# A change to a kernel

A Trainium2 kernel in Tile for eight cores. Each change is traced through the code before it is run; then its result is given, and at the end why.

## The inputs

From the reference program:

~~~python
D_MODEL = 1024
BATCH = 1
SEQ = 512
DEPTH = 2
N_HEADS = 16
HEAD_DIM = D_MODEL // N_HEADS
Q_BLOCK = 128
POOL_WINDOWS = (2, 4, 8, 16)
N_POOL_GROUPS = len(POOL_WINDOWS)
POOL_CH = D_MODEL // N_POOL_GROUPS
N_EXPERTS = 32
N_EXPERT_GROUPS = 4
EXPERTS_PER_GROUP = N_EXPERTS // N_EXPERT_GROUPS
TOPK_GROUPS = 1
TOP_K = 2
D_FF_EXPERT = D_MODEL // 2
EXPERT_BLOCK = 256
N_MIXERS = 2
N_ATTN = (DEPTH + 1) // 2
N_POOL = DEPTH // 2
RMS_EPS = 1e-6
kernel_name = "fox_pool_interleaved_grouped_moe_adaln"
_drawn_inputs = setup_float32
def setup_float32(seed: int = 0) -> dict:
    key = jax.random.key(0)
    ks = jax.random.split(key, 20)
    D, H, E, Fd = D_MODEL, N_HEADS, N_EXPERTS, D_FF_EXPERT
    nrm = lambda k, shape, s: jax.random.normal(k, shape, jnp.float32) * s
    return {
        "x": nrm(ks[0], (BATCH, SEQ, D), 1.0),
        "c": nrm(ks[1], (BATCH, D), 1.0),
        "norm_mix_g": 1.0 + nrm(ks[2], (DEPTH, D), 0.05),
        "norm_ffn_g": 1.0 + nrm(ks[3], (DEPTH, D), 0.05),
        "ada_w": nrm(ks[4], (DEPTH, D, 6 * D), 0.5 * D ** -0.5),
        "ada_b": nrm(ks[5], (DEPTH, 6 * D), 0.01),
        "attn_w_in": nrm(ks[6], (N_ATTN, D, 3 * D + H), D ** -0.5),
        "attn_f_bias": 2.0 + nrm(ks[7], (N_ATTN, H), 0.5),
        "attn_w_o": nrm(ks[8], (N_ATTN, D, D), D ** -0.5),
        "pool_w": nrm(ks[9], (N_POOL, N_POOL_GROUPS, POOL_CH, POOL_CH), POOL_CH ** -0.5),
        "pool_scale": 0.5 + nrm(ks[10], (N_POOL, D), 0.1),
        "router_w": nrm(ks[11], (D, E), D ** -0.5),
        "router_bias": nrm(ks[12], (E,), 0.01),
        "exp_w1": nrm(ks[13], (DEPTH, E, D, Fd), D ** -0.5),
        "exp_w3": nrm(ks[14], (DEPTH, E, D, Fd), D ** -0.5),
        "exp_w2": nrm(ks[15], (DEPTH, E, Fd, D), Fd ** -0.5),
        "norm_final_g": 1.0 + nrm(ks[16], (D,), 0.05),
    }
def setup_float32(seed=0):
    import zlib
    import numpy as np
    out = dict(_drawn_inputs(seed))
    spreads = {}
    factors = {}
    for name, (base, spread) in spreads.items():
        noise = np.random.default_rng([zlib.crc32(name.encode()), seed]).standard_normal(out[name].shape)
        drawn = base * np.exp(spread * noise) if base else spread * noise
        out[name] = __import__('jax').numpy.asarray(drawn.astype(out[name].dtype))
    for name, factor in factors.items():
        out[name] = (out[name] * factor).astype(out[name].dtype)
    return out
def setup_inputs():
    return {k: jnp.asarray(v).astype(jnp.bfloat16) for k, v in setup_float32(0).items()}
~~~

## The kernel

This version passes the check below. Parts that the changes do not touch are left out, as marked.

~~~python
import concourse.bass as bass
import concourse.tile as tile
from concourse import mybir
from concourse.masks import make_identity
from concourse.kernels.custom_comms.mesh import tile_mesh_allgather_device, tile_mesh_alltoall_device
BF = mybir.dt.bfloat16
F32 = mybir.dt.float32
F16 = mybir.dt.float16
ALU = mybir.AluOpType
ACT = mybir.ActivationFunctionType
AX = mybir.AxisListType
G8 = [list(range(8))]
CORES = ("core_a", "core_b", "hbm")
EPS = 1e-6
NB = 5
BW = 64
NSLOT = NB * BW
VS = 512
def input_shard_spec():
    return {"ada_w": (None, None, CORES), "ada_b": (None, CORES)}
def kernel(tc, ins, outs):
    nc = tc.nc
# ... lines 23 to 29 left out
    ):
        att_cm = tc.sbuf_pool(name="att", bufs=1)
        at = att_cm.__enter__()
        def bank(shape, dt=F32):
            return pp.tile(shape, dt, name="b", tag="b")
        mm = nc.tensor.matmul
# ... lines 36 to 38 left out
        FBE = (mybir.EngineType.PE, mybir.EngineType.Activation, mybir.EngineType.DVE, mybir.EngineType.Pool)
        x = ins["x"]
        DEP = mybir.DependencyInfo(mybir.DependencyClass.Sync, mybir.DependencyReason.DATA)
        hist = []
        def load(o, i, depth=0, after=None):
            d = nc.sync.dma_start(out=o, in_=i).ins
            if depth and len(hist) >= depth:
                tc.add_manual_dep(d, hist[-depth].name, DEP, reason="queue depth")
            if after is not None:
                tc.add_manual_dep(d, after.ins.name, DEP, reason="after")
            hist.append(d)
        vec = at.tile([52, 128], BF, name="vec")
        xh = at.tile([128, 4, 1024], F16, name="xh", tag="A8")
        xt = xh[:].bitcast(BF)
        ada = [at.tile([128, 8, 768], BF, name="ada0", tag="ada")]
# ... lines 54 to 56 left out
        load(vec[40:52, :], ins["ada_b"].rearrange("l (c p) -> (l c) p", p=128))
        def load_ada(l, **kw):
            for i in range(4):
                load(ada[l][:, 2 * i:2 * i + 2, :], ins["ada_w"][l, 256 * i:256 * i + 256, :].rearrange("(k p) n -> p k n", p=128), **kw)
# ... lines 61 to 63 left out
        hw = at.tile([128, 7168], F16, name="hw", tag="C16")
# ... lines 65 to 67 left out
        wf = at.tile([128, 8, 2], BF, name="wf")
        load(wf[:], wi[0, :, bass.ds(pid_s * 2 + 3072, 2)].rearrange("(k p) n -> p k n", p=128))
        fb = ap.tile([2, 1], BF, name="fb")
# ... lines 71 to 73 left out
        rw = ap.tile([128, 8, 32], BF, name="rw")
# ... lines 75 to 77 left out
        xo = ap.tile([128, 512], BF, name="xo")
        rbb = ap.tile([128, 32], BF, name="rbb")
        psb = ap.tile([128, 512], BF, name="psb")
        fgb = ap.tile([128, 512], BF, name="fgb")
        poolw = ap.tile([128, 4, 2, 256], BF, name="poolw")
        W = {}
        I32 = mybir.dt.int32
        def load_w(l, key, parts, e=None, depth=2):
            e = pid_s + 8 * key if e is None else e
            for i in parts:
                nm, n, f, bufs = (("w1", 8, 512, 5), ("w3", 8, 512, 5), ("w2", 4, 1024, 4))[i]
                t = wp.tile([128, n, f], BF, name=nm, bufs=bufs)
                v = ins["exp_" + nm][l, bass.ds(e, 1), :, :].rearrange("e (k p) n -> p (e k) n", p=128)
                for q in range(2):
                    a, b = q * n // 2, (q + 1) * n // 2
                    load(t[:, a:b, :], v[:, a:b, :], depth=depth)
                W.setdefault((l, key), {})[i] = t
# ... lines 95 to 100 left out
        ada.append(at.tile([128, 8, 768], BF, name="ada1", tag="ada"))
        load_ada(1, depth=3)
        load_w(0, 0, (0, 1, 2), depth=4)
        load_w(0, 1, (0,), depth=3)
        def load_rest():
            for i in range(4):
                load(wo[:, 2 * i:2 * i + 2, :], wov[:, 2 * i:2 * i + 2, :], depth=2)
            load(poolw[:], ins["pool_w"][0].rearrange("g (k p) n -> p g k n", p=128), depth=2)
            load_w(0, 1, (1, 2))
            for j in range(2, 4):
                load_w(0, j, (0, 1, 2))
        idb = cst.tile([128, 128], BF, name="idb")
        make_identity(nc, idb[:])
        idh = cst.tile([128, 128], F16, name="idh")
        nc.vector.tensor_copy(idh[:], idb[:])
        epsc = cst.tile([128, 1], F32, name="epsc")
        nc.vector.memset(epsc[:], EPS)
        GB = at.tile([64, 512], F16, name="GB")
        nc.vector.memset(GB[:], 0.0)
        warm = at.tile([128, 256], BF, name="warm")
        nc.vector.memset(warm[:], 0.0)
        def keep_warm(n):
            p = bank([128, 256])
            for _ in range(2 * n):
                mm(p[:], idb[:], warm[:], start=True, stop=True)
        pv = bank([128, 52], BF)
        nc.tensor.transpose(pv[:], vec[:], idb[0:52, 0:52])
        cols = cst.tile([128, 52], F32, name="cols")
        nc.vector.tensor_copy(cols[:], pv[:])
        cact = cst.tile([128, 8, 2], BF, name="cact")
        nlexp = "natural_log_exp_and_others"
        def sigmoid(dst, src):
            nc.scalar.activation(dst, src, ACT.Exp, scale=-1.0)
            nc.vector.tensor_scalar(dst, dst, 1e37, 1.0, ALU.min, ALU.add)
            nc.vector.reciprocal(dst, dst)
        csg = cst.tile([128, 8], F32, name="csg")
        sigmoid(csg[:], cols[:, 0:8])
        nc.vector.tensor_mul(csg[:], csg[:], cols[:, 0:8])
        nc.vector.tensor_copy(cact[:, :, 0], csg[:])
        nc.vector.tensor_sub(cact[:, :, 1], csg[:], cact[:, :, 0])
        mods = [{}, {}]
        def modvec(l):
            d = mods[l]
            pm = bank([128, 6, 2])
            for k in range(8):
                for j in range(6):
                    mm(pm[:, j, :], ada[l][:, k, j * 128:j * 128 + 128], cact[:, k, :], start=(k == 0 and j == 0), stop=(k == 7 and j == 5))
            m6 = cst.tile([128, 6], F32, name=f"m6_{l}")
            nc.vector.tensor_add(m6[:], pm[:, :, 0], cols[:, 40 + 6 * l:46 + 6 * l])
            d["m6"] = nc.vector.tensor_add(m6[:], m6[:], pm[:, :, 1])
            mall = cst.tile([128, 8, 6], F32, name=f"mall{l}")
            tile_mesh_allgather_device(tc, mall[:], m6[:], "R p f -> S p R f", replica_groups=G8, stream=f"ada{l}")
            mf = mall[:].rearrange("p r j -> p (r j)")
            for nm, gb, o in (("m", 8 + 8 * l, 0), ("f", 24 + 8 * l, 24)):
                gs = cst.tile([128, 8], F32, name=f"gs{nm}{l}")
                nc.vector.scalar_tensor_tensor(gs[:], mf[:, o + 8:o + 16], 1.0, cols[:, gb:gb + 8], ALU.add, ALU.mult)
                d["gs" + nm] = gs
                d["sh" + nm] = mf[:, o:o + 8]
                d["g" + nm] = mf[:, o + 16:o + 24]
        def gates(l, names=("m", "f")):
            d = mods[l]
            for nm in names:
                pg = bank([128, 512])
                for c in range(8):
                    h = c // 4
                    mm(pg[64 * h:64 * h + 64, (c % 4) * 128:(c % 4) * 128 + 128], d["g" + nm][:, c:c + 1].broadcast_to([128, 64]), idf[:], start=True, stop=True)
                gt = cst.tile([128, 512], F32, name=f"gt{nm}{l}")
                if l == 1 and nm == "m":
                    nc.vector.tensor_mul(gt[:], pg[:], psb[:])
                else:
                    nc.scalar.copy(gt[:], pg[:])
                d["gt" + nm] = gt
        keep_warm(16)
        modvec(0)
        ss = cst.tile([128, 4], F32, name="ss")
        rs = cst.tile([128, 4], F32, name="rs")
        with tc.issue_after(mods[0]["m6"].ins):
            for i in range(4):
                jk = at.tile([128, 1024], BF, name="jk", bufs=2)
                if i % 2:
                    nc.vector.scalar_tensor_tensor(jk[:], xt[:, i, :], 1.0, xt[:, i, :], ALU.mult, ALU.mult, accum_out=ss[:, i:i + 1])
                else:
                    nc.scalar.activation(jk[:], xt[:, i, :], ACT.Square, accum_out=ss[:, i:i + 1])
# ... lines 184 to 192 left out
        attw = at.tile([128, 4096], F16, name="attw", tag="A8")
        idf = cst.tile([128, 128], F32, name="idf")
        nc.vector.tensor_copy(idf[:], idb[:])
        pairm = cst.tile([128, 128], F32, name="pairm")
# ... lines 197 to 199 left out
        ones = cst.tile([128, 128], BF, name="ones")
        nc.vector.memset(ones[:], 1.0)
        ones2 = cst.tile([128, 128], BF, name="ones2")
        nc.vector.memset(ones2[:], 0.0)
        nc.vector.memset(ones2[0:64, :], 1.0)
        i0 = cst.tile([128, 64], F16, name="i0")
        nc.vector.memset(i0[:], 0.0)
        nc.vector.tensor_copy(i0[0:64, :], idb[0:64, 0:64])
        maskU = cst.tile([128, 128], BF, name="maskU")
        nc.gpsimd.memset(maskU[:], 0.0)
        nc.gpsimd.affine_select(out=maskU[:], in_=maskU[:], compare_op=ALU.is_ge, fill=-1e30, base=0, pattern=[[-1, 128]], channel_multiplier=1)
        lst = cst.tile([128, 128], BF, name="lst")
# ... lines 212 to 214 left out
        iot = cst.tile([128, NSLOT], F16, name="iot")
        ioti = at.tile([128, 4 * BW], mybir.dt.int32, name="ioti")
        nc.gpsimd.iota(ioti[:], pattern=[[VS, 4], [1, BW]], base=1, channel_multiplier=0)
        nc.vector.tensor_copy(iot[:, 0:4 * BW], ioti[:])
        iov = cst.tile([128, BW], F32, name="iov")
        iof = cst.tile([128, 128], F16, name="iof")
# ... lines 221 to 223 left out
        basep1 = cst.tile([128, 4, 8], F32, name="basep1")
        for g in range(4):
            nc.vector.memset(basep1[:, g, :], float(g * VS + 1))
        tie = cst.tile([128, 4], F32, name="tie")
        jot = cst.tile([128, 4], F32, name="jot")
        jmp = cst.tile([128, 4], F32, name="jmp")
# ... lines 230 to 233 left out
        mgp = cst.tile([128, 4, 9], BF, name="mgp")
        nc.vector.memset(mgp[:], 0.0)
        y2 = cst.tile([128, 1024], F16, name="y2")
        nc.vector.memset(y2[:], 0.0)
        ohT2 = cst.tile([128, 512], F16, name="ohT2")
        nc.vector.memset(ohT2[:], 0.0)
        rst = cst.tile([128, 4, 9], F32, name="rst")
# ... lines 241 to 243 left out
        for h in range(2):
            sh_ = cst.tile([64, 1], F32, name=f"selc{h}")
            nc.vector.tensor_add(sh_[:], idf[0:64, h:h + 1], idf[0:64, 32 + h:33 + h])
            s_ = cst.tile([64, 128], F16, name=f"selh{h}")
            nc.vector.tensor_copy(s_[:], sh_[:].broadcast_to([64, 128]))
            selh.append(s_)
        def router_prep(l):
            d = mods[l]
            d["rwg"] = cst.tile([128, 8, 32], F32, name=f"rwg{l}")
            nc.vector.tensor_tensor(d["rwg"][:], rwf[:], d["gsf"][:].unsqueeze(2).broadcast_to([128, 8, 32]), ALU.mult)
            pw = bank([128, 32])
            for k in range(8):
                mm(pw[:], d["shf"][:, k:k + 1].broadcast_to([128, 128]), rwf[:, k, :], start=(k == 0), stop=(k == 7))
            d["shw"] = cst.tile([128, 32], F32, name=f"shw{l}")
            nc.vector.tensor_copy(d["shw"][:], pw[:])
        for kk in range(4):
            for u in range(2):
                k = 2 * kk + u
                if u == 0:
                    hlast = nc.vector.tensor_scalar(hT[:, k, :], pts[kk][:, u, :], mods[0]["gsm"][:, k:k + 1], mods[0]["shm"][:, k:k + 1], ALU.mult, ALU.add)
                else:
                    nc.scalar.activation(hT[:, k, :], pts[kk][:, u, :], ACT.Identity, bias=mods[0]["shm"][:, k:k + 1], scale=mods[0]["gsm"][:, k:k + 1])
        pf = bank([2, 512])
        pq, pk, pvv = bank([128, 512]), bank([128, 512]), bank([128, 512])
        for k in range(8):
            mm(pf[:], wf[:, k, :], hT[:, k, :], start=(k == 0), stop=(k == 7))
        for j, p in enumerate((pq, pk, pvv)):
            for k in range(8):
                mm(p[:], win[:, k, j, :], hT[:, k, :], start=(k == 0), stop=(k == 7))
        wo = at.tile([128, 8, 1024], BF, name="wo", tag="C16")
        load_rest()
        rwf = cst.tile([128, 8, 32], F32, name="rwf")
        with tc.issue_after(hlast.ins):
            nc.vector.tensor_copy(rwf[:], rw[:])
        with tc.issue_after(hlast.ins):
            nc.vector.memset(attw[:, 0:1024], 0.0)
        fbf = cst.tile([2, 1], F32, name="fbf")
        with tc.issue_after(hlast.ins):
            nc.vector.tensor_copy(fbf[:], fb[:])
        fx = at.tile([2, 512], F32, name="fx", tag="jk", bufs=2)
        fa = at.tile([2, 512], F32, name="fa", tag="jk", bufs=2)
        nc.vector.tensor_scalar(fx[:], pf[:], fbf[:], -1.0, ALU.add, ALU.mult)
        nc.vector.scalar_tensor_tensor(fa[:], fx[:], -1.0, fx[:], ALU.mult, ALU.min)
        nc.scalar.activation(fa[:], fa[:], ACT.Exp)
        nc.scalar.activation(fa[:], fa[:], ACT.Ln, bias=1.0)
        nc.vector.tensor_scalar(fx[:], fx[:], 0.0, None, ALU.max)
        gc = at.tile([2, 512], F32, name="gc")
        glast = nc.vector.tensor_tensor_scan(gc[:], fa[:], fx[:], 0.0, ALU.add, ALU.add)
# ... lines 292 to 304 left out
        V = attw[:, 2048:2560].rearrange("p (a b) -> p a b", a=4)
# ... lines 306 to 312 left out
        def st1(qb, h):
# ... lines 314 to 318 left out
            nm = tp.tile([128, 1], F32, name="nm", bufs=4)
            nc.vector.reduce_max(nm[:], pl[:, 0:nk], axis=AX.X, negate=True)
            P = at.tile([128, 512], F16, name="P", bufs=4)
            sm = tp.tile([128, 1], F32, name="sm", bufs=4)
# ... lines 323 to 326 left out
        def st2(qb, h):
            P = Ps[qb, h]
            ptr = bank([128, 4, 128], F16)
            for kb in range(qb + 1):
                nc.tensor.transpose(ptr[:, kb, :], P[:, kb * 128:(kb + 1) * 128], idh[:])
            PT = at.tile([128, 4, 128], F16, name="PT", bufs=3)
            if h:
                nc.vector.tensor_copy(PT[:, 0:qb + 1, :], ptr[:, 0:qb + 1, :])
            else:
                nc.scalar.copy(PT[:, 0:qb + 1, :], ptr[:, 0:qb + 1, :])
            PTs[qb, h] = PT
        def st3(qb, h):
            for kb in range(qb + 1):
                mm(po[64 * h:64 * h + 64, qb * 128:qb * 128 + 128], V[:, kb, 64 * h:64 * h + 64], PTs[qb, h][:, kb, :], start=(kb == 0), stop=(kb == qb))
        for i in range(len(pairs) + 3):
            if i < len(pairs):
                st1(*pairs[i])
            if 0 <= i - 2 < len(pairs):
                st2(*pairs[i - 2])
            if 0 <= i - 3 < len(pairs):
                st3(*pairs[i - 3])
        oT = attw[:, 2560:3072].rearrange("p (s t) -> p s t", s=8)
        nc.scalar.copy(attw[:, 2560:3072], po[:])
        oR = at.tile([128, 8, 64], F16, name="oR")
        tile_mesh_alltoall_device(tc, oR[:], oT, replica_groups=G8)
        gates(0, ("m",))
        router_prep(0)
        modvec(1)
        xr = ap.tile([128, 512], F32, name="xr")
        py = bank([128, 512])
        for k in range(8):
            for h in range(2):
                mm(py[64 * h:64 * h + 64, :], oR[:, k, :], wo[:, k, 512 * h:512 * h + 512], start=(k == 0), stop=(k == 7))
        nc.vector.tensor_mul(xr[:], py[:], mods[0]["gtm"][:])
        nc.vector.tensor_add(xr[:], xr[:], xo[:])
        att_cm.__exit__(None, None, None)
        mo_cm = tc.sbuf_pool(name="moe", bufs=1)
        mo = mo_cm.__enter__()
        def rstd():
            jk = tp.tile([128, 512], BF, name="jk2")
            s = tp.tile([128, 1], F32, name="s")
            nc.scalar.activation(jk[:], xr[:], ACT.Square, accum_out=s[:])
            p = bank([128, 1])
            mm(p[:], pairm[:], s[:], start=True, stop=True)
            r = tp.tile([128, 1], F32, name="r")
            nc.scalar.activation(r[:], p[:], ACT.Ln, scale=1.0 / 1024, bias=epsc[:])
            nc.scalar.activation(r[:], r[:], ACT.Exp, scale=-0.5)
            return r
        xb = mo.tile([128, 512], F16, name="xb")
        def fallback(l, e, hall, dgg, fk, snd):
            gs, sh = mods[l]["gsf"], mods[l]["shf"]
            wfb = mo.tile([128, 4096], BF, name="wfb", tag="O8")
            fbig = mo.tile([128, 3072], F16, name="fbig", tag="h32")
            ohf = fbig[:, 0:1024].rearrange("p (r n) -> p r n", r=8)
            for r in range(8):
                nc.vector.tensor_scalar(ohf[:, r, :], iof[:], fk[:, r:r + 1], None, ALU.is_equal)
            nc.vector.tensor_scalar(fk[:], fk[:], -128.0, None, ALU.add)
            XF = fbig[:, 1024:2048].rearrange("p (k n) -> p k n", k=8)
            for k in range(8):
                h, c = k // 4, k % 4
                px = bank([128, 128])
                for r in range(8):
                    mm(px[:], hall[64 * h:64 * h + 64, r, c * 128:c * 128 + 128], ohf[64 * h:64 * h + 64, r, :], start=(r == 0), stop=(r == 7))
                nc.vector.tensor_scalar(XF[:, k, :], px[:], gs[:, k:k + 1], sh[:, k:k + 1], ALU.mult, ALU.add)
            oTf = fbig[:, 2048:2560]
            pt2 = bank([128, 512])
            for r in range(8):
                mm(pt2[:, r * 64:r * 64 + 64], ohf[:, r, :], dgg[:, r, :], start=True, stop=True)
            nc.vector.tensor_copy(oTf, pt2[:])
            hf = []
            for nm in ("w1", "w3"):
                nc.gpsimd.dma_start(out=wfb[:].rearrange("p (k n) -> p k n", k=8), in_=ins["exp_" + nm][l, bass.ds(e, 1), :, :].rearrange("e (k p) n -> p (e k) n", p=128))
                pa = bank([128, 4, 128])
                for f in range(4):
                    for k in range(8):
                        mm(pa[:, f, :], wfb[:, k * 512 + f * 128:k * 512 + f * 128 + 128], XF[:, k, :], start=(k == 0), stop=(k == 7))
                hf.append(pa)
            sf = mo.tile([128, 4, 128], F32, name="sf")
            sigmoid(sf[:], hf[0][:])
            nc.vector.tensor_mul(sf[:], sf[:], hf[0][:])
            h16 = fbig[:, 2560:3072].rearrange("p (f n) -> p f n", f=4)
            nc.vector.tensor_mul(h16, sf[:], hf[1][:])
            nc.gpsimd.dma_start(out=wfb[:].rearrange("p (k n) -> p k n", k=4), in_=ins["exp_w2"][l, bass.ds(e, 1), :, :].rearrange("e (k p) n -> p (e k) n", p=128))
            yf = mo.tile([128, 1024], F16, name="yf")
            for h in range(2):
                p2 = bank([128, 512])
                for f in range(4):
                    mm(p2[:], h16[:, f, :], wfb[:, f * 1024 + 512 * h:f * 1024 + 512 * h + 512], start=(f == 0), stop=(f == 3))
                nc.vector.tensor_copy(yf[:, 512 * h:512 * h + 512], p2[:])
            for s in range(8):
                pc = bank([128, 512])
                for h in range(2):
                    mm(pc[64 * h:64 * h + 64, :], oTf[:, s * 64:s * 64 + 64], yf[:, 512 * h:512 * h + 512], start=True, stop=True)
                tf = tp.tile([128, 512], F32, name="t", bufs=1)
                nc.vector.tensor_mul(tf[:], pc[:], mods[l]["gtf"][:])
                sv = snd[:, :, s, :]
                nc.vector.tensor_tensor(sv, sv, tf[:].rearrange("p (q c) -> p q c", q=2), ALU.add)
        def moe(l):
            gs, sh = mods[l]["gsf"], mods[l]["shf"]
            h32 = mo.tile([128, 8, 2, 64], F32, name="h32", tag="h32")
            hall = mo.tile([128, 8, 512], F16, name="hall", tag="H8")
            oh = mo.tile([128, 8, NSLOT], F16, name="oh", tag="O8")
            ohT = mo.tile([128, 2, 512], F16, name="ohT")
            dgg = mo.tile([128, 8, 64], F16, name="dgg")
            XT = mo.tile([128, 8, NSLOT], F16, name="XT", tag="X8")
            pt = bank([128, 4, 128])
            for c in range(4):
                nc.tensor.transpose(pt[:, c, :], xr[:, c * 128:(c + 1) * 128], idf[:])
            r_ = rstd()
            for h in range(2):
                cp = nc.vector.tensor_copy if h else nc.scalar.copy
                cp(h32[:, 4 * h:4 * h + 4, :, :], pt[:, :, 64 * h:64 * h + 64].unsqueeze(2).broadcast_to([128, 4, 2, 64]))
            nc.vector.tensor_scalar(xb[:], xr[:], r_[:], None, ALU.mult)
            tile_mesh_allgather_device(tc, hall[:], xb[:], "R p f -> S p R f", replica_groups=G8, stream="h")
            pr = bank([128, 32])
            for k in range(8):
                last = mm(pr[:], h32[:, k, :, :].rearrange("p a b -> p (a b)"), mods[l]["rwg"][:, k, :], start=(k == 0), stop=(k == 7))
            sc = tp.tile([128, 32], F32, name="sc")
            nc.vector.scalar_tensor_tensor(sc[:], pr[:], r_[:], mods[l]["shw"][:], ALU.mult, ALU.add)
            sigmoid(sc[:], sc[:])
            sel = tp.tile([128, 4, 8], F32, name="sel")
            nc.vector.tensor_add(sel[:].rearrange("p a b -> p (a b)"), sc[:], rbb[:])
            m8 = tp.tile([128, 4, 8], F32, name="m8")
            for g in range(4):
                nc.vector.max(m8[:, g, :], sel[:, g, :])
            gsc = tp.tile([128, 4], F32, name="gsc")
            nc.vector.tensor_add(gsc[:], m8[:, :, 0], m8[:, :, 1])
            gmx = tp.tile([128, 1], F32, name="gmx")
            nc.vector.reduce_max(gmx[:], gsc[:], axis=AX.X)
            gmk = tp.tile([128, 4], F32, name="gmk")
            nc.vector.tensor_scalar(gmk[:], gsc[:], gmx[:], None, ALU.is_ge)
            mk = tp.tile([128, 4, 8], F32, name="mk")
            nc.vector.tensor_tensor(mk[:], sel[:], m8[:, :, 1:2].broadcast_to([128, 4, 8]), ALU.is_ge)
            nc.vector.tensor_tensor(mk[:], mk[:], gmk[:].unsqueeze(2).broadcast_to([128, 4, 8]), ALU.mult)
            gu = tp.tile([128, 8, 4], F32, name="gu")
            gsum = tp.tile([128, 1], F32, name="gsum")
            nc.vector.scalar_tensor_tensor(gu[:].rearrange("p s g -> p g s"), sc[:].rearrange("p (g s) -> p g s", g=4), 1.0, mk[:], ALU.mult, ALU.mult, accum_out=gsum[:])
            grc = tp.tile([128, 8, 4], F32, name="grc")
            tile_mesh_alltoall_device(tc, grc[:], gu[:], replica_groups=G8, stream="g")
            rg = tp.tile([128, 1], F32, name="rg")
            nc.vector.reciprocal(rg[:], gsum[:])
            if l == 0:
                with tc.issue_after(last.ins):
                    gates(0, ("f",))
                    gates(1)
                    router_prep(1)
            f2 = lambda t: t[:].rearrange("p a b -> p (a b)")
            mg = mgp[:, :, 1:9]
            nc.vector.tensor_scalar(mg.rearrange("p g r -> p r g"), grc[:], 0.0, None, ALU.is_gt)
            exc = tp.tile([128, 4, 9], BF, name="exc")
            nc.vector.tensor_tensor_scan(f2(exc), f2(rst), f2(mgp), 0.0, ALU.mult, ALU.add)
            pp9 = bank([128, 4, 9])
            mm(f2(pp9), ones2[:], f2(exc), start=True, stop=False)
            mm(pp9[:, :, 0:8], lst[:], mg, start=False, stop=True)
            ppos = pp9[:, :, 0:8]
            ctb = tp.tile([128, 4], F32, name="ctb")
            nc.vector.tensor_add(ctb[:], pp9[:, :, 8], tie[:])
            cmx = tp.tile([128, 1], F32, name="cmx")
            nc.vector.reduce_max(cmx[:], ctb[:], axis=AX.X)
            am = tp.tile([128, 4], F32, name="am")
            nc.vector.scalar_tensor_tensor(am[:], ctb[:], cmx[:], jmp[:], ALU.is_lt, ALU.mult)
            t1 = tp.tile([128, 4, 8], F32, name="t1")
            nc.vector.scalar_tensor_tensor(t1[:], ppos, float(BW), mg, ALU.is_ge, ALU.mult)
            vm = tp.tile([128, 4, 8], F32, name="vm")
            nc.vector.tensor_add(vm[:], ppos, basep1[:])
            nc.vector.tensor_mul(vm[:], vm[:], mg)
            s1 = tp.tile([128, 4, 8], F32, name="s1")
            nc.vector.tensor_tensor(s1[:], t1[:], am[:].unsqueeze(2).broadcast_to([128, 4, 8]), ALU.mult)
            nc.vector.tensor_add(s1[:], s1[:], vm[:])
            jt = tp.tile([128, 4], F32, name="jt")
            jf = tp.tile([128, 1], F32, name="jf")
            nc.vector.scalar_tensor_tensor(jt[:], am[:], 1.0, jot[:], ALU.is_lt, ALU.mult, accum_out=jf[:])
            jv = tp.tile([128, 1], F32, name="jv")
            nc.vector.tensor_scalar(jv[:], jf[:], float(VS), None, ALU.mult)
            nc.vector.tensor_scalar(iot[:, 4 * BW:], iov[:], jv[:], None, ALU.add)
            sl = tp.tile([128, 8], F32, name="sl")
# ... lines 503 to 505 left out
            gtk = tp.tile([128, 8], F32, name="gtk")
# ... lines 507 to 517 left out
            hd = tp.tile([128, 4], F32, name="hd")
            nc.vector.tensor_scalar(hd[:], am[:], 1.0, float(BW), ALU.is_lt, ALU.mult)
            nc.vector.scalar_tensor_tensor(hd[:], pp9[:, :, 8], float(-BW), hd[:], ALU.add, ALU.subtract)
            ri = tp.tile([128, 1], I32, name="ri")
            rf = tp.tile([128, 1], F32, name="rf")
            nc.vector.tensor_scalar(hd[:], hd[:], 0.0, None, ALU.max)
            nc.vector.tensor_reduce(rf[:], hd[:], axis=AX.X, op=ALU.add)
            nc.vector.tensor_copy(ri[:], rf[:])
            fk = tp.tile([128, 8], F32, name="fk")
            un = tp.tile([128, 4, 8], F32, name="un")
            cap = tp.tile([128, 4], F32, name="cap")
            nc.vector.tensor_scalar(cap[:], am[:], 1.0, float(BW), ALU.is_lt, ALU.mult)
            nc.vector.tensor_scalar(cap[:], cap[:], float(BW), None, ALU.add)
            nc.vector.tensor_tensor(un[:], ppos, cap[:].unsqueeze(2).broadcast_to([128, 4, 8]), ALU.is_ge)
            nc.vector.tensor_mul(un[:], un[:], vm[:])
            nc.vector.tensor_reduce(fk[:], un[:].rearrange("p g r -> p r g"), axis=AX.X, op=ALU.add)
            ji = tp.tile([128, 1], I32, name="ji")
# ... lines 535 to 546 left out
            for kt in range(3):
                pt2 = bank([128, 512])
                for r in range(8):
                    if kt < 2:
                        mm(pt2[:, r * 64:r * 64 + 64], oh[:, r, kt * 128:kt * 128 + 128], dgg[:, r, :], start=True, stop=True)
                    else:
                        mm(pt2[0:64, r * 64:r * 64 + 64], oh[:, r, 256:320], dgg[:, r, :], start=True, stop=True)
                if kt < 2:
                    nc.vector.tensor_copy(ohT[:, kt, :], pt2[:])
                else:
                    nc.vector.tensor_copy(ohT2[0:64, :], pt2[0:64, :])
            yall = mo.tile([128, 2, 1024], F16, name="yall")
            hhs = {}
            def g1(b):
                w1, w3 = (W[l, b if b < 4 else "x"][i] for i in range(2))
                pab = bank([128, 2, 4, BW])
                for q, w in enumerate((w1, w3)):
                    for f in range(4):
                        for k in range(8):
                            mm(pab[:, q, f, :], w[:, k, f * 128:f * 128 + 128], XT[:, k, b * BW:(b + 1) * BW], start=(k == 0), stop=(k == 7))
                sl_ = tp.tile([128, 4, BW], F32, name="silu")
                nc.scalar.activation(sl_[:], pab[:, 0, :, :], ACT.Silu)
                hh = tp.tile([128, 4, BW], F16, name="hh", bufs=3)
                nc.vector.tensor_mul(hh[:], sl_[:], pab[:, 1, :, :])
                hhs[b] = hh
            def g2(b):
                p2 = [bank([128, 512]), bank([128, 512])]
                for h in range(2):
                    for f in range(4):
                        for u in range(2):
                            mm(p2[h][64 * u:64 * u + 64, :], hhs[b + u][:, f, :], W[l, b + u][2][:, f, 512 * h:512 * h + 512], start=(f == 0), stop=(f == 3))
                nc.scalar.copy(yall[:, b // 2, 0:512], p2[0][:])
                nc.vector.tensor_copy(yall[:, b // 2, 512:1024], p2[1][:])
# ... lines 580 to 592 left out
            snd = mo.tile([128, 2, 8, 256], F16, name="snd", tag="X8")
            rcv = mo.tile([128, 2, 8, 256], F16, name="rcv", tag="O8")
# ... lines 595 to 610 left out
            with fits.Else():
                for n in range(4 * VS // 128):
                    fallback(l, pid_a + n * 128 // VS * 8, hall, dgg, fk, snd)
            for q in range(2):
                tile_mesh_alltoall_device(tc, rcv[:, q, :, :], snd[:, q, :, :], replica_groups=G8, stream=f"y{q}")
            for q in range(2):
                pz = bank([128, 256])
                for r in range(8):
                    mm(pz[:], idh[:], rcv[:, q, r, :], start=(r == 0), stop=(r == 7))
                xq = xr[:, 256 * q:256 * q + 256]
                nc.vector.scalar_tensor_tensor(xq, pz[:], rg[:], xq, ALU.mult, ALU.add)
        pid_v = nc.vector.partition_id()
        ci = cst.tile([128, 64], I32, name="ci")
        nc.gpsimd.iota(ci[:], pattern=[[1, 64]], base=1, channel_multiplier=0)
        cf = cst.tile([128, 64], F32, name="cf")
        nc.vector.tensor_copy(cf[:], ci[:])
        flag = cst.tile([128, 8], F32, name="flag")
        nc.vector.memset(flag[:], 1.0)
        nc.vector.memset(flag[:, 0:1], 0.0)
        fl = cst.tile([128, 1], F32, name="fl")
        nc.vector.tensor_copy(fl[:], flag[:, bass.ds(pid_v, 1)])
        nc.vector.tensor_scalar(fl[:], fl[:], 64.0, None, ALU.mult)
        nc.vector.tensor_scalar(cf[:], cf[:], fl[:], None, ALU.add)
        bo = mo.tile([128, 4, 64], F32, name="bo")
        bh = mo.tile([64, 4, 64], F16, name="bh")
        nc.gpsimd.memset(bo[0:64, :, :], 1.0)
        for w in range(4):
            win_ = 2 << w
            b_ = bo[0:64, w, :]
            nc.gpsimd.affine_select(out=b_, in_=b_, compare_op=ALU.is_ge, fill=0.0, base=0, pattern=[[1, 64]], channel_multiplier=-1)
            nc.gpsimd.affine_select(out=b_, in_=b_, compare_op=ALU.is_ge, fill=0.0, base=win_ - 1, pattern=[[-1, 64]], channel_multiplier=1)
            h_ = bh[0:32, w, :]
            nc.vector.memset(h_, 1.0 / win_)
            nc.gpsimd.affine_select(out=h_, in_=h_, compare_op=ALU.is_ge, fill=0.0, base=win_ - 33, pattern=[[-1, 64]], channel_multiplier=1)
        nc.vector.tensor_copy(bh[32:64, :, :], bh[0:32, :, :])
        for w in range(4):
            rcw = tp.tile([64, 64], F32, name="rcw")
            tc.add_manual_dep(nc.vector.tensor_scalar(rcw[:], cf[0:64, :], float(2 << w), None, ALU.min).ins, glast.ins.name, mybir.DependencyInfo(mybir.DependencyClass.NoSync, mybir.DependencyReason.DATA), reason="late")
            nc.vector.reciprocal(rcw[:], rcw[:])
            nc.vector.tensor_mul(bo[0:64, w, :], bo[0:64, w, :], rcw[:])
            nc.vector.tensor_sub(bo[0:64, w, :], bo[0:64, w, :], idf[0:64, 0:64])
        nc.vector.tensor_copy(bo[64:128, :, :], bo[0:64, :, :])
        moe(0)
        r_ = rstd()
        hr = mo.tile([64, 9, 512], F16, name="hr", tag="O8")
        nc.vector.memset(hr[:, 0, :], 0.0)
        tl = mo.tile([64, 512], F16, name="tl")
        nc.scalar.activation(tl[0:32, :], xr[32:64, :], ACT.Copy, scale=r_[32:64, :])
        nc.vector.tensor_scalar(tl[32:64, :], xr[96:128, :], r_[96:128, :], None, ALU.mult)
        tile_mesh_allgather_device(tc, hr[:, 1:9, :], tl[:], "R p f -> S p R f", replica_groups=G8, stream="halo")
        bor = mo.tile([128, 4, 64], F32, name="bor")
        nc.vector.tensor_scalar(bor[:], bo[:], r_[:], None, ALU.mult)
        pq2 = [bank([128, 4, 64]), bank([128, 4, 64])]
        for c in range(4):
            for h in range(2):
                mm(pq2[h][:, c, :], xr[64 * h:64 * h + 64, c * 128:c * 128 + 128], bor[64 * h:64 * h + 64, 2 * h + c // 2, :], start=(c == 0), stop=False)
        hal = mo.tile([64, 512], F16, name="hal")
# ... lines 668 to 671 left out
        pl_ = mo.tile([128, 8, 64], F16, name="pl_")
        for h in range(2):
            nc.vector.tensor_tensor(pl_[:, 4 * h:4 * h + 4, :], pq2[h][:], mods[1]["gsm"][:, 4 * h:4 * h + 4].unsqueeze(2).broadcast_to([128, 4, 64]), ALU.mult)
        pyy = bank([128, 512])
        for g2 in range(2):
            for kk in range(2):
                for h in range(2):
                    g = 2 * h + g2
                    mm(pyy[64 * h:64 * h + 64, 256 * g2:256 * g2 + 256], pl_[:, 2 * g + kk, :], poolw[:, g, kk, :], start=(kk == 0), stop=(kk == 1))
        t = tp.tile([128, 512], F32, name="t", bufs=1)
        nc.vector.tensor_mul(t[:], pyy[:], mods[1]["gtm"][:])
        nc.vector.tensor_add(xr[:], xr[:], t[:])
        moe(1)
        r_ = rstd()
        of = mo.tile([128, 2, 256], BF, name="of")
        ofa = mo.tile([128, 2, 8, 256], BF, name="ofa", tag="O8")
        for q in range(2):
            c = slice(256 * q, 256 * q + 256)
            nc.vector.scalar_tensor_tensor(of[:, q, :], xr[:, c], r_[:], fgb[:, c], ALU.mult, ALU.mult)
            tile_mesh_allgather_device(tc, ofa[:, q, :, :], of[:, q, :], "R p f -> S p R f", replica_groups=G8, stream=f"o{q}")
        for q in range(2):
# ... lines 693 to 698 left out
~~~

## The check

Each version is built for the chip and then run in the instruction-level simulator with its race detector on. The run must end, and the outputs must be finite and agree with the reference within bounds. A version can fail by a data race, a semaphore race, a deadlock, NaN or inf, wrong values, a read of memory that it has not written, or a refusal by the build. The simulator fills memory that was never written with NaN and refuses most reads of bytes that still belong to an earlier tile. Tile gives a tile its slot at its first write; tiles of one tag take their slots in the order in which the code first writes them, while other ready work may be reordered; a deadlock over slots is found when the kernel is built.

## Change 1, to the kernel above

~~~diff
--- before.py
+++ after.py
@@ -139,6 +139,7 @@
         nc.vector.tensor_copy(cact[:, :, 0], csg[:])
         nc.vector.tensor_sub(cact[:, :, 1], csg[:], cact[:, :, 0])
         mods = [{}, {}]
+        GO = {}
         def modvec(l):
             d = mods[l]
             pm = bank([128, 6, 2])
@@ -156,19 +157,21 @@
                 nc.vector.scalar_tensor_tensor(gs[:], mf[:, o + 8:o + 16], 1.0, cols[:, gb:gb + 8], ALU.add, ALU.mult)
                 d["gs" + nm] = gs
                 d["sh" + nm] = mf[:, o:o + 8]
-                d["g" + nm] = mf[:, o + 16:o + 24]
+                GO[nm] = o + 16
+            d["mf"] = mf
         def gates(l, names=("m", "f")):
             d = mods[l]
+            g16 = cst.tile([128, 48], F16, name=f"g16{l}{names[0]}")
+            nc.vector.tensor_copy(g16[:], d["mf"])
             for nm in names:
                 pg = bank([128, 512])
                 for c in range(8):
                     h = c // 4
-                    mm(pg[64 * h:64 * h + 64, (c % 4) * 128:(c % 4) * 128 + 128], d["g" + nm][:, c:c + 1].broadcast_to([128, 64]), idf[:], start=True, stop=True)
+                    mm(pg[64 * h:64 * h + 64, (c % 4) * 128:(c % 4) * 128 + 128], g16[:, GO[nm] + c:GO[nm] + c + 1].broadcast_to([128, 64]), idh[:], start=True, stop=True)
                 gt = cst.tile([128, 512], F32, name=f"gt{nm}{l}")
+                nc.scalar.copy(gt[:], pg[:])
                 if l == 1 and nm == "m":
-                    nc.vector.tensor_mul(gt[:], pg[:], psb[:])
-                else:
-                    nc.scalar.copy(gt[:], pg[:])
+                    nc.gpsimd.tensor_mul(gt[:], gt[:], psb[:])
                 d["gt" + nm] = gt
         keep_warm(16)
         modvec(0)
@@ -247,15 +250,29 @@
             s_ = cst.tile([64, 128], F16, name=f"selh{h}")
             nc.vector.tensor_copy(s_[:], sh_[:].broadcast_to([64, 128]))
             selh.append(s_)
+        def split3(dst, src, shape, nm):
+            t = tp.tile(shape, F32, name="sp" + nm, bufs=1)
+            nc.vector.tensor_copy(dst(0), src)
+            nc.vector.tensor_sub(t[:], src, dst(0))
+            nc.vector.tensor_copy(dst(1), t[:])
+            return nc.vector.tensor_sub(dst(2), t[:], dst(1))
         def router_prep(l):
             d = mods[l]
-            d["rwg"] = cst.tile([128, 8, 32], F32, name=f"rwg{l}")
-            nc.vector.tensor_tensor(d["rwg"][:], rwf[:], d["gsf"][:].unsqueeze(2).broadcast_to([128, 8, 32]), ALU.mult)
-            pw = bank([128, 32])
+            rwg = tp.tile([128, 8, 32], F32, name="rwg", bufs=1)
+            nc.vector.tensor_tensor(rwg[:], rw[:], d["gsf"][:].unsqueeze(2).broadcast_to([128, 8, 32]), ALU.mult)
+            rwb = d["rwb"] = cst.tile([128, 3, 8, 32], BF, name=f"rwb{l}")
+            split3(lambda b: rwb[:, b, :, :], rwg[:], [128, 8, 32], "w")
+            shb = cst.tile([128, 3, 8], BF, name=f"shb{l}")
+            split3(lambda b: shb[:, b, :], d["shf"], [128, 8], "s")
+            pw = bank([32, 3])
             for k in range(8):
-                mm(pw[:], d["shf"][:, k:k + 1].broadcast_to([128, 128]), rwf[:, k, :], start=(k == 0), stop=(k == 7))
+                mm(pw[:], rw[:, k, :], shb[:, :, k], start=(k == 0), stop=(k == 7))
+            shc = cst.tile([32, 1], F32, name=f"shc{l}")
+            nc.vector.tensor_reduce(shc[:], pw[:], axis=AX.X, op=ALU.add)
+            pw2 = bank([128, 32])
+            mm(pw2[:], shc[:].broadcast_to([32, 128]), idf[0:32, 0:32], start=True, stop=True)
             d["shw"] = cst.tile([128, 32], F32, name=f"shw{l}")
-            nc.vector.tensor_copy(d["shw"][:], pw[:])
+            nc.vector.tensor_copy(d["shw"][:], pw2[:])
         for kk in range(4):
             for u in range(2):
                 k = 2 * kk + u
@@ -272,9 +289,6 @@
                 mm(p[:], win[:, k, j, :], hT[:, k, :], start=(k == 0), stop=(k == 7))
         wo = at.tile([128, 8, 1024], BF, name="wo", tag="C16")
         load_rest()
-        rwf = cst.tile([128, 8, 32], F32, name="rwf")
-        with tc.issue_after(hlast.ins):
-            nc.vector.tensor_copy(rwf[:], rw[:])
         with tc.issue_after(hlast.ins):
             nc.vector.memset(attw[:, 0:1024], 0.0)
         fbf = cst.tile([2, 1], F32, name="fbf")
@@ -349,29 +363,34 @@
         nc.scalar.copy(attw[:, 2560:3072], po[:])
         oR = at.tile([128, 8, 64], F16, name="oR")
         tile_mesh_alltoall_device(tc, oR[:], oT, replica_groups=G8)
+        def rstd(src, pool=None, nm="r"):
+            jk = tp.tile([128, 512], BF, name="jk2")
+            s = tp.tile([128, 1], F32, name="s")
+            nc.scalar.activation(jk[:], src[:], ACT.Square, accum_out=s[:])
+            p = bank([128, 1])
+            mm(p[:], pairm[:], s[:], start=True, stop=True)
+            r = (pool or tp).tile([128, 1], F32, name=nm)
+            nc.scalar.activation(r[:], p[:], ACT.Ln, scale=1.0 / 1024, bias=epsc[:])
+            nc.scalar.activation(r[:], r[:], ACT.Exp, scale=-0.5)
+            return r
         gates(0, ("m",))
         router_prep(0)
         modvec(1)
+        rs0 = rstd(xo, cst, "rs0")
+        ri0 = cst.tile([128, 1], F32, name="ri0")
+        nc.vector.reciprocal(ri0[:], rs0[:])
         xr = ap.tile([128, 512], F32, name="xr")
         py = bank([128, 512])
         for k in range(8):
             for h in range(2):
                 mm(py[64 * h:64 * h + 64, :], oR[:, k, :], wo[:, k, 512 * h:512 * h + 512], start=(k == 0), stop=(k == 7))
-        nc.vector.tensor_mul(xr[:], py[:], mods[0]["gtm"][:])
-        nc.vector.tensor_add(xr[:], xr[:], xo[:])
+        for q in range(2):
+            c = slice(256 * q, 256 * q + 256)
+            nc.vector.tensor_mul(xr[:, c], py[:, c], mods[0]["gtm"][:, c])
+            nc.vector.tensor_add(xr[:, c], xr[:, c], xo[:, c])
         att_cm.__exit__(None, None, None)
         mo_cm = tc.sbuf_pool(name="moe", bufs=1)
         mo = mo_cm.__enter__()
-        def rstd():
-            jk = tp.tile([128, 512], BF, name="jk2")
-            s = tp.tile([128, 1], F32, name="s")
-            nc.scalar.activation(jk[:], xr[:], ACT.Square, accum_out=s[:])
-            p = bank([128, 1])
-            mm(p[:], pairm[:], s[:], start=True, stop=True)
-            r = tp.tile([128, 1], F32, name="r")
-            nc.scalar.activation(r[:], p[:], ACT.Ln, scale=1.0 / 1024, bias=epsc[:])
-            nc.scalar.activation(r[:], r[:], ACT.Exp, scale=-0.5)
-            return r
         xb = mo.tile([128, 512], F16, name="xb")
         def fallback(l, e, hall, dgg, fk, snd):
             gs, sh = mods[l]["gsf"], mods[l]["shf"]
@@ -421,28 +440,69 @@
                 nc.vector.tensor_mul(tf[:], pc[:], mods[l]["gtf"][:])
                 sv = snd[:, :, s, :]
                 nc.vector.tensor_tensor(sv, sv, tf[:].rearrange("p (q c) -> p q c", q=2), ALU.add)
+        pid_v = nc.vector.partition_id()
+        bo = mo.tile([128, 4, 64], F32, name="bo")
+        bh = mo.tile([64, 4, 64], F16, name="bh")
+        def pool_consts():
+            ci = cst.tile([128, 64], I32, name="ci")
+            nc.gpsimd.iota(ci[:], pattern=[[1, 64]], base=1, channel_multiplier=0)
+            cf = cst.tile([128, 64], F32, name="cf")
+            nc.vector.tensor_copy(cf[:], ci[:])
+            flag = cst.tile([128, 8], F32, name="flag")
+            nc.vector.memset(flag[:], 1.0)
+            nc.vector.memset(flag[:, 0:1], 0.0)
+            fl = cst.tile([128, 1], F32, name="fl")
+            nc.vector.tensor_copy(fl[:], flag[:, bass.ds(pid_v, 1)])
+            nc.vector.tensor_scalar(fl[:], fl[:], 64.0, None, ALU.mult)
+            nc.vector.tensor_scalar(cf[:], cf[:], fl[:], None, ALU.add)
+            nc.gpsimd.memset(bo[0:64, :, :], 1.0)
+            for w in range(4):
+                win_ = 2 << w
+                b_ = bo[0:64, w, :]
+                nc.gpsimd.affine_select(out=b_, in_=b_, compare_op=ALU.is_ge, fill=0.0, base=0, pattern=[[1, 64]], channel_multiplier=-1)
+                nc.gpsimd.affine_select(out=b_, in_=b_, compare_op=ALU.is_ge, fill=0.0, base=win_ - 1, pattern=[[-1, 64]], channel_multiplier=1)
+                h_ = bh[0:32, w, :]
+                nc.vector.memset(h_, 1.0 / win_)
+                nc.gpsimd.affine_select(out=h_, in_=h_, compare_op=ALU.is_ge, fill=0.0, base=win_ - 33, pattern=[[-1, 64]], channel_multiplier=1)
+            nc.vector.tensor_copy(bh[32:64, :, :], bh[0:32, :, :])
+            for w in range(4):
+                rcw = tp.tile([64, 64], F32, name="rcw")
+                nc.vector.tensor_scalar(rcw[:], cf[0:64, :], float(2 << w), None, ALU.min)
+                nc.vector.reciprocal(rcw[:], rcw[:])
+                nc.vector.tensor_mul(bo[0:64, w, :], bo[0:64, w, :], rcw[:])
+                nc.vector.tensor_sub(bo[0:64, w, :], bo[0:64, w, :], idf[0:64, 0:64])
+            nc.vector.tensor_copy(bo[64:128, :, :], bo[0:64, :, :])
         def moe(l):
             gs, sh = mods[l]["gsf"], mods[l]["shf"]
-            h32 = mo.tile([128, 8, 2, 64], F32, name="h32", tag="h32")
+            xhl = mo.tile([128, 2, 512], F16, name="xhl")
+            xT = mo.tile([128, 2, 4, 128], F16, name="xT", tag="h32")
             hall = mo.tile([128, 8, 512], F16, name="hall", tag="H8")
             oh = mo.tile([128, 8, NSLOT], F16, name="oh", tag="O8")
             ohT = mo.tile([128, 2, 512], F16, name="ohT")
             dgg = mo.tile([128, 8, 64], F16, name="dgg")
             XT = mo.tile([128, 8, NSLOT], F16, name="XT", tag="X8")
-            pt = bank([128, 4, 128])
-            for c in range(4):
-                nc.tensor.transpose(pt[:, c, :], xr[:, c * 128:(c + 1) * 128], idf[:])
-            r_ = rstd()
-            for h in range(2):
-                cp = nc.vector.tensor_copy if h else nc.scalar.copy
-                cp(h32[:, 4 * h:4 * h + 4, :, :], pt[:, :, 64 * h:64 * h + 64].unsqueeze(2).broadcast_to([128, 4, 2, 64]))
+            for q in range(2):
+                c = slice(256 * q, 256 * q + 256)
+                nc.scalar.activation(xhl[:, 0, c], xr[:, c], ACT.Copy, scale=rs0[:])
+                nc.vector.scalar_tensor_tensor(xhl[:, 1, c], xr[:, c], rs0[:], xhl[:, 0, c], ALU.mult, ALU.subtract)
+            pts2 = [bank([128, 4, 128], F16), bank([128, 4, 128], F16)]
+            for q in range(2):
+                for c in range(4):
+                    nc.tensor.transpose(pts2[q][:, c, :], xhl[:, q, c * 128:(c + 1) * 128], idh[:])
+            nc.vector.tensor_copy(xT[:, 0, :, :], pts2[0][:])
+            nc.scalar.copy(xT[:, 1, :, :], pts2[1][:])
+            r_ = rstd(xr)
             nc.vector.tensor_scalar(xb[:], xr[:], r_[:], None, ALU.mult)
             tile_mesh_allgather_device(tc, hall[:], xb[:], "R p f -> S p R f", replica_groups=G8, stream="h")
+            rr = tp.tile([128, 1], F32, name="rr")
+            nc.vector.tensor_mul(rr[:], r_[:], ri0[:])
             pr = bank([128, 32])
-            for k in range(8):
-                last = mm(pr[:], h32[:, k, :, :].rearrange("p a b -> p (a b)"), mods[l]["rwg"][:, k, :], start=(k == 0), stop=(k == 7))
+            trm = [(q, k, b) for q in range(2) for k in range(8) for b in range(3 - q)]
+            for n, (q, k, b) in enumerate(trm):
+                h, c = k // 4, k % 4
+                last = mm(pr[:], xT[:, q, c, 64 * h:64 * h + 64].unsqueeze(1).broadcast_to([128, 2, 64]), mods[l]["rwb"][:, b, k, :], start=(n == 0), stop=(n == len(trm) - 1))
             sc = tp.tile([128, 32], F32, name="sc")
-            nc.vector.scalar_tensor_tensor(sc[:], pr[:], r_[:], mods[l]["shw"][:], ALU.mult, ALU.add)
+            nc.vector.scalar_tensor_tensor(sc[:], pr[:], rr[:], mods[l]["shw"][:], ALU.mult, ALU.add)
             sigmoid(sc[:], sc[:])
             sel = tp.tile([128, 4, 8], F32, name="sel")
             nc.vector.tensor_add(sel[:].rearrange("p a b -> p (a b)"), sc[:], rbb[:])
@@ -460,16 +520,15 @@
             nc.vector.tensor_tensor(mk[:], mk[:], gmk[:].unsqueeze(2).broadcast_to([128, 4, 8]), ALU.mult)
             gu = tp.tile([128, 8, 4], F32, name="gu")
             gsum = tp.tile([128, 1], F32, name="gsum")
-            nc.vector.scalar_tensor_tensor(gu[:].rearrange("p s g -> p g s"), sc[:].rearrange("p (g s) -> p g s", g=4), 1.0, mk[:], ALU.mult, ALU.mult, accum_out=gsum[:])
+            glu = nc.vector.scalar_tensor_tensor(gu[:].rearrange("p s g -> p g s"), sc[:].rearrange("p (g s) -> p g s", g=4), 1.0, mk[:], ALU.mult, ALU.mult, accum_out=gsum[:])
             grc = tp.tile([128, 8, 4], F32, name="grc")
             tile_mesh_alltoall_device(tc, grc[:], gu[:], replica_groups=G8, stream="g")
             rg = tp.tile([128, 1], F32, name="rg")
             nc.vector.reciprocal(rg[:], gsum[:])
             if l == 0:
-                with tc.issue_after(last.ins):
+                with tc.issue_after(glu.ins):
                     gates(0, ("f",))
                     gates(1)
-                    router_prep(1)
             f2 = lambda t: t[:].rearrange("p a b -> p (a b)")
             mg = mgp[:, :, 1:9]
             nc.vector.tensor_scalar(mg.rearrange("p g r -> p r g"), grc[:], 0.0, None, ALU.is_gt)
@@ -530,7 +589,7 @@
             nc.vector.tensor_scalar(cap[:], cap[:], float(BW), None, ALU.add)
             nc.vector.tensor_tensor(un[:], ppos, cap[:].unsqueeze(2).broadcast_to([128, 4, 8]), ALU.is_ge)
             nc.vector.tensor_mul(un[:], un[:], vm[:])
-            nc.vector.tensor_reduce(fk[:], un[:].rearrange("p g r -> p r g"), axis=AX.X, op=ALU.add)
+            lfk = nc.vector.tensor_reduce(fk[:], un[:].rearrange("p g r -> p r g"), axis=AX.X, op=ALU.add)
             ji = tp.tile([128, 1], I32, name="ji")
             nc.vector.tensor_copy(ji[:], jf[:])
             jr = nc.sync.value_load(ji[0:1, 0:1], min_val=0, max_val=3)
@@ -544,6 +603,10 @@
                 load_w(1, 1, (0, 1, 2))
                 for j in range(2, 4):
                     load_w(1, j, (0, 1, 2))
+            if l == 0:
+                with tc.issue_after(lfk.ins):
+                    router_prep(1)
+                    pool_consts()
             for kt in range(3):
                 pt2 = bank([128, 512])
                 for r in range(8):
@@ -619,39 +682,8 @@
                     mm(pz[:], idh[:], rcv[:, q, r, :], start=(r == 0), stop=(r == 7))
                 xq = xr[:, 256 * q:256 * q + 256]
                 nc.vector.scalar_tensor_tensor(xq, pz[:], rg[:], xq, ALU.mult, ALU.add)
-        pid_v = nc.vector.partition_id()
-        ci = cst.tile([128, 64], I32, name="ci")
-        nc.gpsimd.iota(ci[:], pattern=[[1, 64]], base=1, channel_multiplier=0)
-        cf = cst.tile([128, 64], F32, name="cf")
-        nc.vector.tensor_copy(cf[:], ci[:])
-        flag = cst.tile([128, 8], F32, name="flag")
-        nc.vector.memset(flag[:], 1.0)
-        nc.vector.memset(flag[:, 0:1], 0.0)
-        fl = cst.tile([128, 1], F32, name="fl")
-        nc.vector.tensor_copy(fl[:], flag[:, bass.ds(pid_v, 1)])
-        nc.vector.tensor_scalar(fl[:], fl[:], 64.0, None, ALU.mult)
-        nc.vector.tensor_scalar(cf[:], cf[:], fl[:], None, ALU.add)
-        bo = mo.tile([128, 4, 64], F32, name="bo")
-        bh = mo.tile([64, 4, 64], F16, name="bh")
-        nc.gpsimd.memset(bo[0:64, :, :], 1.0)
-        for w in range(4):
-            win_ = 2 << w
-            b_ = bo[0:64, w, :]
-            nc.gpsimd.affine_select(out=b_, in_=b_, compare_op=ALU.is_ge, fill=0.0, base=0, pattern=[[1, 64]], channel_multiplier=-1)
-            nc.gpsimd.affine_select(out=b_, in_=b_, compare_op=ALU.is_ge, fill=0.0, base=win_ - 1, pattern=[[-1, 64]], channel_multiplier=1)
-            h_ = bh[0:32, w, :]
-            nc.vector.memset(h_, 1.0 / win_)
-            nc.gpsimd.affine_select(out=h_, in_=h_, compare_op=ALU.is_ge, fill=0.0, base=win_ - 33, pattern=[[-1, 64]], channel_multiplier=1)
-        nc.vector.tensor_copy(bh[32:64, :, :], bh[0:32, :, :])
-        for w in range(4):
-            rcw = tp.tile([64, 64], F32, name="rcw")
-            tc.add_manual_dep(nc.vector.tensor_scalar(rcw[:], cf[0:64, :], float(2 << w), None, ALU.min).ins, glast.ins.name, mybir.DependencyInfo(mybir.DependencyClass.NoSync, mybir.DependencyReason.DATA), reason="late")
-            nc.vector.reciprocal(rcw[:], rcw[:])
-            nc.vector.tensor_mul(bo[0:64, w, :], bo[0:64, w, :], rcw[:])
-            nc.vector.tensor_sub(bo[0:64, w, :], bo[0:64, w, :], idf[0:64, 0:64])
-        nc.vector.tensor_copy(bo[64:128, :, :], bo[0:64, :, :])
         moe(0)
-        r_ = rstd()
+        r_ = rstd(xr)
         hr = mo.tile([64, 9, 512], F16, name="hr", tag="O8")
         nc.vector.memset(hr[:, 0, :], 0.0)
         tl = mo.tile([64, 512], F16, name="tl")
@@ -679,10 +711,12 @@
                     g = 2 * h + g2
                     mm(pyy[64 * h:64 * h + 64, 256 * g2:256 * g2 + 256], pl_[:, 2 * g + kk, :], poolw[:, g, kk, :], start=(kk == 0), stop=(kk == 1))
         t = tp.tile([128, 512], F32, name="t", bufs=1)
-        nc.vector.tensor_mul(t[:], pyy[:], mods[1]["gtm"][:])
-        nc.vector.tensor_add(xr[:], xr[:], t[:])
+        for q in range(2):
+            c = slice(256 * q, 256 * q + 256)
+            nc.vector.tensor_mul(t[:, c], pyy[:, c], mods[1]["gtm"][:, c])
+            nc.vector.tensor_add(xr[:, c], xr[:, c], t[:, c])
         moe(1)
-        r_ = rstd()
+        r_ = rstd(xr)
         of = mo.tile([128, 2, 256], BF, name="of")
         ofa = mo.tile([128, 2, 8, 256], BF, name="ofa", tag="O8")
         for q in range(2):
~~~

### Trace

1. Hunks in order.
 - `gates`: `d["mf"]` and `GO` replace `d["g"+nm]`; a new `g16` F16 [128,48] and `idh` feed the matmul; the `psb` product moves to gpsimd.
 - `router_prep`: `split3` gives `rwb` and `shb` as three BF parts; banks `pw` [32,3] and `pw2`; `rwf` goes.
 - `rstd(src, pool, nm)` moves up; `rs0`, `ri0` in `cst`; the `xr` residual is done in halves.
 - The pool constants become `pool_consts()`; `bo`, `bh` are declared before `moe`.
 - `moe`: `xhl`, `xT` (tag h32) and banks `pts2` replace `h32`; 40 router matmuls; `rr`.
 - `glu`, `lfk` become anchors; `router_prep(1)` and `pool_consts()` run after the loads.
 - The later `rstd` calls take `xr`; the pool residual is done in halves.

2. Gates: are the offsets and names right? `modvec` runs (nm,o) = ("m",0), ("f",24), so `GO` is 16 and 40 for both layers. For m, c=0 reads column 16 and c=7 column 23; for f, 40 to 47, the last of 48. The old slice was `mf[:, o + 16:o + 24]`, the same columns. The tile names are g160m, g160f and g161m, three distinct tags. Both matmul operands are F16, K=128, 64 output partitions at 0 or 64. The four columns blocks of one half are separate single matmuls, each 128 columns of the 2 KiB bank, none accumulating, so a later `start` clearing bits costs nothing. Rounding a gate to F16 costs about 2^-11 relative, the size of rounding the kernel already has in `P`, `V` and `xb`.

3. Can the gpsimd multiply reach PSUM? `nc.scalar.copy(gt[:], pg[:])` empties the bank first, and `nc.gpsimd.tensor_mul(gt[:], gt[:], psb[:])` has only SBUF operands: `gt` in `cst`, `psb` in `ap`. The Trainium skill's PSUM page bars GpSimd from PSUM, and this does not touch it. Tile tracks ACT write, Pool read-write and the later DVE read of `gtm` through `gt`. `psb` was read here before, so its load is still the producer.

4. Router weights: `rwg` = `rw`*`gsf` in fp32. `split3` stores bf16(a), then t=a-hi, then bf16(t), then t-mid. Three 8-bit significands cover the fp32 one. All of `rwb[:,0..2]` is written, as is all of `shb[:,0..2,:]`. Tags spw, sps and rwg have one buffer; call 1 comes long after call 0's last read. No printed line still reads `rwf`, `d["rwg"]` or `h32`.

5. Bias path: `mm(pw[:], rw[:, k, :], shb[:, :, k])` has lhsT [128,32], rhs [128,3] with step 8, output [32,3], k 0 to 7, start at 0 and stop at 7. The reduce along X gives [32,1] fp32, the total of the three parts. `pw2` uses lhsT [32,128] (a step-0 broadcast) and `idf[0:32,0:32]`, so out[p,e] = shc[e] on every p. That equals the old `shw`, since `rw` is exact in BF. `idf` exists before the first call.

6. `rs0`: who writes before the read? `xo` is allocated in `ap` and was already read to form `xr` in the version before the change, while `pairm` and `epsc` are in `cst`. `rstd(xo, cst, "rs0")` writes `s` by the accumulator, `p` by one matmul, then `r` by Ln and Exp. `rs0` and `ri0` sit in `cst`, so the closing of `att` does not free them. `jk2` and `s` are in `tp`, which outlives both.

7. Split activations. For q=0,1 the columns 0:256 and 256:512 of both `xhl` planes are written: hi = f16(xr*rs0), lo = xr*rs0 - hi. In the later loop q means plane: `xhl[:, q, c*128:...]`, c 0 to 3, covers all 512 columns. Each `pts2[q]` is 4*128*2 = 1024 B, within a bank. The transposes write F16, input dtype, with unit-step runs of 128 elements, so the pair-writing rule of the PSUM page leaves each element in place. Both planes of `xT` are then filled by one copy each.

8. Router matmul. `trm` holds 8*3 + 8*2 = 40 entries. n=0 is (0,0,0), start; n=23 is (0,7,2); n=24 is (1,0,0); n=39 is (1,7,1), stop. For k=5, h=1, c=1: `xT[:, q, 1, 64:128]` holds features of chunk 5 for the 64 tokens, since partitions 64 to 127 of `xr` hold the second feature half. The broadcast to [128,2,64] repeats tokens so M=128, as `h32` did. The contraction dimension is still dim 0, with step 0 only in a free dim. Mixed F16 stationary with BF moving is a pair of 2-byte types. Omitted is lo times the third part, near 2^-27. Is the scale restored? `rr` = r_*(1/rs0), so pr*rr = r_*sum(xr*rwg), as before, for layer 1 too.

9. Does a three-dimensional stationary operand pass the build? Dims of step 0 by 2 and step 1 by 64 fit the start-address-and-pairs form in the SBUF page's account of an operand. The free size is 128, the array's width. No printed check rejects it; it remains a mild doubt.

10. Order and slots. `issue_after(glu.ins)` binds DVE instructions only; `g16`'s copy follows `glu`, and PE waits on `g16`. `glu` depends on nothing in `gates`. `issue_after(lfk.ins)` likewise: `lfk` reads `un`, made from `pp9`, which precedes `router_prep(1)`. Its banks `pw` and `pw2` are each drained by a DVE instruction needing only earlier work, and `pw2` depends on `pw`'s reduce. No cycle appears. Lines 535 to 546 are partly left out.

11. Moved constants: `bo` and `bh` get first writes inside `moe(0)`, own tags, and are read after it. `cf` keeps `ci`, `fl` and `pid_v`. The removed `glast` edge was NoSync, so no data wait goes with it. `bo` halves and `bh` halves are still all written. Does the code sit in an If? It is at `moe` level, before the `fits` block.

12. Tag h32: `xT` is 2048 B, `fbig` 6144 B, so the slot size stays. `xT`'s last reader is the router matmul, before any `fallback`; layer 1's `xT` follows `fbig`. Space: `xhl` adds 2048 B to `mo`; `tp` adds about 2080 B; `cst` trades 3072 B for 3072 B plus a few hundred. The total cannot be formed, with pool headers left out.

13. The residual halves cover columns 0:512, and the first half reads the bank only after all sixteen matmuls by tracked dependency.

14. Weighing: the riskiest new access is the broadcast stationary read of `xT`, closed by the two full-plane copies and its count of 128 columns. Space and operand acceptance remain the doubts. The forecast is that the version passes.

Verdict before the run: it passes the check (chance of passing: 77 in 100).

### Result

The version was refused by the build.

~~~text
AssertionError: matmul: the stationary operand (lhsT) lowers to [[1024, 128], [0, 2], [1, 64]], which must be a [K, M] pattern with exactly one free dimension (got 3 dims including the partition dim); slice or rearrange lhsT so its free dims merge (the compiler back end: "RHS AP can only have one free dimension")
~~~

## Why change 1 failed

Another version passed the same check. Against the failing version (the hunks that bear on the fault; 3 others are left out):

~~~diff
--- before.py
+++ after.py
@@ -500,7 +500,8 @@
             trm = [(q, k, b) for q in range(2) for k in range(8) for b in range(3 - q)]
             for n, (q, k, b) in enumerate(trm):
                 h, c = k // 4, k % 4
-                last = mm(pr[:], xT[:, q, c, 64 * h:64 * h + 64].unsqueeze(1).broadcast_to([128, 2, 64]), mods[l]["rwb"][:, b, k, :], start=(n == 0), stop=(n == len(trm) - 1))
+                for u in range(2):
+                    mm(pr[64 * u:64 * u + 64, :], xT[:, q, c, 64 * h:64 * h + 64], mods[l]["rwb"][:, b, k, :], start=(n == 0), stop=(n == len(trm) - 1))
             sc = tp.tile([128, 32], F32, name="sc")
             nc.vector.scalar_tensor_tensor(sc[:], pr[:], rr[:], mods[l]["shw"][:], ALU.mult, ALU.add)
             sigmoid(sc[:], sc[:])
~~~

The message names the stationary operand of a matmul that lowers to `[[1024, 128], [0, 2], [1, 64]]`. Only the new router matmul fits. `xT` is `[128, 2, 4, 128]`, so a partition row is 2*4*128 = 1024 elements. `xT[:, q, c, 64 * h:64 * h + 64].unsqueeze(1).broadcast_to([128, 2, 64])` adds a dim of step 0, count 2, before step 1, count 64.

The rule, from the message, is that lhsT must be [K, M] with exactly one free dimension. Two free dims merge only if the outer step equals the inner extent, here 64; it is 0, so they stay apart and the builder asserts. The first entry of `trm` already has this shape.

The earlier kernel met the same need by writing the repeat into memory: `h32` is `[128, 8, 2, 64]`, and `.rearrange("p a b -> p (a b)")` over contiguous dims merges into 128. Its other broadcast stationaries, such as `broadcast_to([128, 64])` of one column, have a single free dim of step 0.

The repair drops the broadcast: `for u in range(2):` issues two matmuls with a plain 64-column lhsT into `pr[64 * u:64 * u + 64, :]`. This cures it: the operand is legal and both output halves are still written, each starting its own sums in separate partition quadrants.

On a chip. The build refuses this version, so no program exists and nothing reaches a chip.

The trace in hindsight. Step 9 reached the exact operand and closed it wrongly. It wrote "Dims of step 0 by 2 and step 1 by 64 fit the start-address-and-pairs form" and "No printed check rejects it; it remains a mild doubt". The SBUF page's general operand form was taken as what a stationary operand may have, and the absence of a rule closed the step. Step 8 likewise passed it: "The contraction dimension is still dim 0, with step 0 only in a free dim". Neither asked whether the two free dims merge.

The printed code gave the hint: the removed line flattened `h32` before using it as lhsT, and the visible stationaries such as `w[:, k, f * 128:f * 128 + 128]` have one free dim. Step 14 then named this as the riskiest access but closed it by the write of `xT` and the count of 128, which do not bear on its form.

Step 10's "`issue_after(glu.ins)` binds DVE instructions only" is true, because `glu` is a DVE instruction. Step 2's "four columns blocks" is only a wording slip.

To carry over. When a change feeds a matmul a new stationary operand, write its [step, count] pairs and check that the free dims merge into one; a step-0 repeat in front of a contiguous run does not, so store the repeat, for example, or split it over several matmuls.
